# A change to a kernel

A Trainium2 kernel in raw Bass. Each change is traced through the code before it is run; then its result is given, and at the end why.

## The inputs

From the reference program:

~~~python
D_MODEL = 1024
BATCH = 1
SEQ = 256
DEPTH = 2
HEAD_DIM = 64
GRID_W = 64
Q_BLOCK = 128
EPS = 1e-6
NEG_BIG = -1e30
F_MIN = 1e-6
A_HEADS = 6
A_KV_HEADS = 2
ROPE_THETA = 10000.0
B_HEADS = 4
B_KEY_DIM = 64
B_CHUNK = 64
C_HEADS = 6
C_KV_HEADS = 2
C_BRANCHES = ((128, 1), (512, 4), (2048, 16))
D_FF = 2816
CONV_W = 3
A_W = A_HEADS * HEAD_DIM
B_W = B_HEADS * HEAD_DIM
B_K = B_HEADS * B_KEY_DIM
C_W = C_HEADS * HEAD_DIM
MIX_W = A_W + B_W + C_W
SPLITS = (A_W, A_KV_HEADS * HEAD_DIM, A_KV_HEADS * HEAD_DIM,
          B_K, B_K, B_K, B_W, B_W,
          C_W, C_KV_HEADS * HEAD_DIM, C_KV_HEADS * HEAD_DIM)
IN_W = sum(SPLITS)
CONV_CH = 512
CONV_K = 3
FOX_HEADS = 8
FOX_WIDTH = FOX_HEADS * HEAD_DIM
EVEN_IN = 3 * CONV_CH + 3 * FOX_WIDTH + FOX_HEADS
NSA_GROUPS = 4
NSA_HPG = 4
NSA_HEADS = NSA_GROUPS * NSA_HPG
NSA_WIDTH = NSA_HEADS * HEAD_DIM
NSA_KV = NSA_GROUPS * HEAD_DIM
CMP_LEN = 32
CMP_STRIDE = 16
SLC_LEN = 64
SLC_TOPN = 16
WINDOW = 512
SLC_QCHUNK = 16
def setup_inputs(seed=0):
    out = dict(first_inputs(seed))
    for name, value in second_inputs(seed + 1).items():
        if name != "x":
            out[name + "_2"] = value
    return out
def setup_inputs(seed=0):
    import zlib
    import numpy as np
    out = dict(_drawn_inputs(seed))
    spreads = {}
    factors = {'norm_g': 4.089,
     'a_q_norm': 8.0,
     'a_k_norm': 8.0,
     'b_out_norm': 8.0,
     'c_q_norm': 8.0,
     'c_k_norm': 8.0,
     'conv_b': 5.767,
     'ada_b_2': 5.015,
     'norm_g_2': 2.739,
     'even_q_g_2': 56.248,
     'even_k_g_2': 56.525,
     'odd_b_gate_2': 64.0,
     'odd_q_g_2': 47.817,
     'odd_k_g_2': 43.206,
     'odd_cmp_pos_2': 50.295,
     'rel_table_2': 26.28,
     'even_b_f_2': 30.912,
     'odd_cmp_w1_2': 3.312,
     'odd_cmp_w2_2': 2.738,
     'peer_w_q_2': 3.102,
     'peer_keys_2': 3.149,
     'peer_u_2': 3.807,
     'peer_v_2': 3.122}
    for name, (base, spread) in spreads.items():
        noise = np.random.default_rng([zlib.crc32(name.encode()), seed]).standard_normal(out[name].shape)
        drawn = base * np.exp(spread * noise) if base else spread * noise
        out[name] = jnp.asarray(drawn.astype(out[name].dtype))
    for name, factor in factors.items():
        out[name] = (out[name] * factor).astype(out[name].dtype)
    return out
~~~

## The kernel

This version passes the check below. Parts that the changes do not touch are left out, as marked.

~~~python
import math
from contextlib import ExitStack
import numpy as np
import concourse.bass as bass
from concourse import mybir
F32 = mybir.dt.float32
BF16 = mybir.dt.bfloat16
U32 = mybir.dt.uint32
ALU = mybir.AluOpType
ACT = mybir.ActivationFunctionType
AX = mybir.AxisListType
P = 128
D = 1024
T = 256
HD = 64
DC = D // P
TT = T // P
# ... lines 18 to 31 left out
PH, NK, TOPK = 8, 128, 16
# ... lines 33 to 39 left out
B_PEER = (B_FOX + U_FOX + U_PQ, B_FOX + U_FOX + U_PQ + 2 * NK + U_NSA + U_PQ)
B_NSA = B_PEER[0] + 2 * NK
FOX_ORDER = (6, 7, 8, 9, 12, 0, 1, 2, 3, 4, 5, 10, 11)
NSA_ORDER = (0, 1, 2, "w1", 3, 4, 5, 6, 7, 8, 10, 9)
NG = NK // RING
PAIRS = 64
HB = PH // 2
# ... lines 47 to 142 left out
def heads(w, hs):
    return np.concatenate([w[:, h * HD:(h + 1) * HD] for h in hs], 1)
def lay_out(x):
    A = np.asarray
# ... lines 147 to 193 left out
    for l in range(DEPTH):
# ... lines 195 to 198 left out
        tiles += [heads(bq, (h, h)) for h in range(4)]
        tiles += [heads(aq, (p, p + 3)) for p in range(3)] + [ak]
        tiles += [heads(cq, (p, p + 3)) for p in range(3)] + [ck]
# ... lines 202 to 228 left out
    jobs |= {k: [tile_unit(heads(w[:, :1024], pr)) for pr in pairs[2 * k - 4:2 * k - 2]] for k in range(2, 6)}
# ... lines 230 to 247 left out
    keys = np.zeros((DEPTH, P, 2, NK), f32)
# ... lines 249 to 251 left out
    u = g["peer_u_2"].reshape(DEPTH, NK, NK, DC, P)
    out["peer_u"] = np.ascontiguousarray(u.transpose(0, 2, 4, 3, 1)).reshape(DEPTH, NK, P, UNIT)
    v = g["peer_v_2"].reshape(DEPTH, NK, NK, D)
    out["peer_v"] = np.ascontiguousarray(v.transpose(0, 2, 1, 3))
    rows = np.empty((DEPTH, NK, NK, 2, D), f32)
    rows[:, :, :, 0] = g["peer_u_2"].reshape(DEPTH, NK, NK, D).transpose(0, 2, 1, 3)
    rows[:, :, :, 1] = out["peer_v"]
    out["peer_rows"] = rows.reshape(DEPTH * NK * NK, 2 * D)
    return out
def build(nc, io, out):
    ctx = ExitStack()
    with ctx:
        sb = lambda name, shape, dt=F32: ctx.enter_context(nc.sbuf_tensor(name, shape, dt))
        sems = {}
        def sem(name):
            if name not in sems:
                sems[name] = ctx.enter_context(nc.semaphore(name))
            return sems[name]
# ... lines 270 to 374 left out
        acts = arena[:, 0:NK * ND].rearrange("p (j t) -> p j t", t=ND)
        acts_g = arena[:, 0:NK * ND].rearrange("p (g k t) -> p g k t", k=RING, t=ND)
        rows = arena[:, NK * ND:NK * ND + ROWS * 2 * D].rearrange("p (b x) -> p b x", b=ROWS)
        tail = NK * ND + ROWS * 2 * D
# ... lines 379 to 383 left out
        top[0] = NK // 2 * ND
        qP = place(PH, T)
        sP = place(TT, PH, 2, NK)
        wk = place(2, NK)
# ... lines 388 to 396 left out
        assert top[0] <= NK * ND
        gsum = sb("gsum", [P, TT, PH])
        chT = sb("chT", [P, 5, ND])
        keysb = sb("keysb", [P, 2 * NK])
# ... lines 401 to 406 left out
        eid = keysb[:, 0:NR].bitcast(U32)
        row_gate = keysb[:, NR:2 * NR]
        dist = [b[:, 0:2 * P].bitcast(BF16).rearrange("p (t x) -> p t x", t=4) for b in (std, rstd)]
        HALF = NK // 2
        PARTS = 3
        extra_b = extra[:, :].bitcast(BF16)
        hot_r = extra_b[:, 0:8 * P].rearrange("p (b t x) -> p b t x", b=2, t=4)
        hot_c = extra_b[:, 8 * P:8 * P + 8 * PARTS * HALF].rearrange("p (b t s x) -> p b t s x", b=2, t=4, s=PARTS)
        staged = extra[0:NS, 0:D]
        tokens_in = lambda p, i: (sem(f"xn_in{i}"), 16 * (P // SETS[i][1]) * (p + 1))
        row_act = extra[:, 1280:1280 + NR]
        part_b = extra_b[:, 3072:3072 + ND]
        lev = [ctx.enter_context(nc.psum_tensor(f"lev{i}", [P, 1024], F32)) for i in range(2)]
        four = ctx.enter_context(nc.psum_tensor("banks", [P, 2048], F32))
        banks = [four[:, 512 * i:512 * (i + 1)] for i in range(4)]
        gate_banks = [[lev[k][:, :] for k in range(2)], [four[:, 1024 * k:1024 * (k + 1)] for k in range(2)]]
        S = lambda u: lev[u % 2][:, :].rearrange("p (h k) -> p h k", h=2)[:, :, 0:T]
        job = {}
        NATT = 12
        def plan(name, n, first=0):
            for i in range(first, first + n):
                job[name + (i,)] = len(job)
        def plan_attention(name, n, units=1, beside={}):
            for step in range(n + 4):
                for other in beside.get(step, ()):
                    plan(other, 1)
                if 0 <= step - 3 < n:
                    plan(("pt", *name), 1, step - 3)
                if 0 <= step - 4 < n and (step - 4) % units == 0:
                    plan(name, 1, (step - 4) // units)
        def plan_halves(o):
            for t in range(TT):
# ... lines 439 to 447 stand in the diff
        for l in range(DEPTH):
            if l == 0:
                plan(("norm", 0), 1)
            plan(("in", l), 7)
            plan(("statA", l), 2)
            plan(("in", l), 2, 7)
            plan(("statC", l), 2)
            plan(("rot", l), 2)
            plan(("in", l), 2, 9)
            plan_attention(("att", l), NATT, 1, {2: [("ob", l)], NATT: [("statB", l)]})
            plan(("out", l), 3)
            plan_halves(2 * l + 1)
            plan(("up", l), FC)
            plan(("down", l), 3)
            plan_halves(2 * l + 2)
        for k in FOX_ORDER:
            plan(("fin",), 1, k)
            if k == 0:
                plan(("statF",), 4)
        plan_attention(("attF",), 8)
        plan(("foxout",), 3)
        plan_halves(5)
        plan_keys(0)
        plan(("norm", 6), 1)
        beside = {3: [("kc", 1, 0), ("vc", 2, 0)], 4: [("statK", 1, 0)], 6: [("statN", 4, 0)], 8: [("statN", 2, 4)],
                  10: [("cs", 2, 0)], 9: [("ct", 1, 0)]}
        for k in NSA_ORDER:
            plan(("cmp",) if k == "w1" else ("nin",), 2 if k == "w1" else 1, 0 if k == "w1" else k)
            for name, n, first in beside.get(k, ()):
                plan((name,), n, first)
        plan_attention(("attN",), 32, 2)
        plan(("nsaout",), 3)
        plan_halves(7)
        plan_keys(1)
        bank_of = lambda *j: banks[job[j] % 4]
        filled = lambda *j: (sem(f"filled{job[j] % 4}"), job[j] // 4 + 1)
        freed = lambda *j: (sem(f"freed{job[j] % 4}"), job[j] // 4 + 1)
        PTb = lambda *j: bank_of("pt", *j)[:, :].rearrange("p (h c q) -> p h c q", h=2, c=2)
# ... lines 486 to 536 left out
        half_of = lambda t: slice(t * P, (t + 1) * P)
# ... lines 538 to 541 left out
        def counter(eng, chain):
            n = {}
            def seq(ins, signal=chain, value=None):
                if value is None:
                    n[signal] = n.get(signal, 0) + 1
                    ins.then_inc(sem(signal), 1)
                    eng.wait_ge(sem(signal), n[signal])
                else:
                    ins.then_inc(signal, 1)
                    eng.wait_ge(signal, value)
            return seq
        @ex.sync
        def _(sp):
# ... lines 555 to 559 left out
            def load_ada(k):
                for _ in range(min(k, EARLY - ada_n[0])):
# ... lines 562 to 564 left out
                    elif n >= 16:
# ... lines 566 to 580 left out
            for l in range(DEPTH):
                turns = iter(ADA_TURNS[l][1:])
                for k in range(0 if l else RING, U_LAYER):
# ... lines 584 to 595 left out
                    elif at - U_UP in (8, 13, 18):
# ... lines 597 to 599 left out
            def load_experts(p):
                for side in range(2):
                    base = B_PEER[p] + side * NK
                    groups = io[("peer_u", "peer_v")[side]][p].rearrange("(g k) p n -> g k p n", k=RING)
# ... lines 604 to 609 left out
            sp.dma_start(keysb[:, :], io["small"][:, 2 * P:4 * P]).then_inc(sem("keys_in"), 16)
# ... lines 611 to 616 left out
            for k in range(U_NSA + U_PQ):
                load_unit(io["stream_nsa"][k], B_NSA + k)
                if k == 6:
                    sp.wait_ge(sem("sums_y"), 1)
                    sp.dma_start(bias.rearrange("p h k -> p (h k)"), io["rel"]).then_inc(sem("rel_in"), 16)
                    sp.dma_start(keysb[:, :], io["small"][:, 4 * P:6 * P]).then_inc(sem("keys_in"), 16)
# ... lines 623 to 628 left out
        def _(pe):
            state = {"unit": -1, "pending": 0, "held": 0}
            def mm(o, lhsT, rhs, start=True, stop=True, signal=None, **kw):
                ins = nc.tensor.matmul(o, lhsT, rhs, start=start, stop=stop, **kw)
                if signal is not None:
                    ins.then_inc(signal, 1)
                elif state["pending"]:
                    ins.then_inc(sem("units_used"), 1)
                    state["pending"] -= 1
            def next_unit(hold=False):
                if hold:
                    state["held"] += 1
                elif state["unit"] >= 0:
# ... lines 642 to 647 left out
            def open_job(*j):
                if job[j] >= 4:
                    pe.wait_ge(freed(*j)[0], freed(*j)[1] - 1)
                return bank_of(*j)
            def norm_stat(o):
                b = open_job("norm", o, 0)
                for c in range(DC):
                    if c % 2 == 0:
                        pe.wait_ge(sem("sq_ready"), 4 * o + c // 2 + 1)
                    mm(b[:, 0:T], ones, sq[:, c], c == 0, c == DC - 1, filled("norm", o, 0)[0] if c == DC - 1 else None)
            def norm_part(o, t, chunks):
                b = open_job("norm", o, t) if 0 in chunks else bank_of("norm", o, t)
                for c in chunks:
                    if t == 0 and c == 6:
                        pe.wait_ge(sem("sq_half"), HALVED.index(o) + 1)
                    elif c % 2 == 0:
                        pe.wait_ge(sem("sq_ready"), 4 * o + c // 2 + 1)
                    mm(b[:, 0:P], ones, sq[:, c, half_of(t)], c == 0, c == DC - 1,
                       None if c < DC - 1 else filled("norm", o, t)[0])
            def last_tiles(o, src):
                w = [next_unit(), next_unit(hold=True)]
                for t in range(TT):
                    b = open_job("half", o, t)
                    for k in range(2):
                        for c in range(DC):
                            mm(b[:, k * P:(k + 1) * P], w[k][:, c], src[:, c, half_of(t)], c == 0, c == DC - 1,
# ... lines 674 to 677 left out
            def first_tiles(j, o):
                n = HALVED.index(o)
                b = open_job(*j)
                w = [next_unit(), next_unit(hold=True)]
                for t in range(TT):
                    for k in range(2):
                        for c in range(DC):
                            if k == 0:
                                pe.wait_ge(*((sem("h_ready"), DC * o + c + 1) if t else (sem("h_half"), DC * n + c + 1)))
                            mm(b[:, k * T + t * P:k * T + (t + 1) * P], w[k][:, c], hT[:, c, half_of(t)], c == 0, c == DC - 1,
# ... lines 688 to 690 left out
            def tile_T(b, k, src, signal, first=False, h0=0, before={}, order=range(DC)):
                w = next_unit()
                for i, c in enumerate(order):
                    for sv in before.get(c, ()):
                        pe.wait_ge(*sv)
                    if first:
                        pe.wait_ge(sem("h_ready"), h0 + c + 1)
                    mm(b[:, k * T:(k + 1) * T], w[:, c], src[:, c], i == 0, i == DC - 1,
                       signal if i == DC - 1 else None)
            def tile_nat(b, k, signal):
                w = next_unit()
                for t in range(TT):
                    for c in range(DC):
                        last = t == TT - 1 and c == DC - 1
                        mm(b[:, k * T + t * P:k * T + (t + 1) * P], hT[:, c, t * P:(t + 1) * P], w[:, c],
                           c == 0, c == DC - 1, signal if last else None)
            def stat(name, l, n, ready, value, src=sq):
                pe.wait_ge(sem(ready), value)
                for i in range(n):
                    b = open_job(name, l, i)
                    mm(b[:, :], blk, src[:, 2 * i:2 * i + 2], signal=filled(name, l, i)[0])
            def start_tiles():
                b = [open_job("in", 0, k) for k in range(4)]
                pe.wait_ge(sem("zero_set"), 1)
                for bank in b:
                    mm(bank[:, :], zero[:, :], xT[:, 0:2])
# ... lines 717 to 729 left out
            def level(l, k):
# ... lines 731 to 740 left out
                side = slice(0, HD) if k == 6 else slice(HD, P) if k == 7 else slice(0, P)
                out_ = lev[g % 2][:, :].rearrange("p (h t q) -> p h t q", h=4, t=TT)
                for h in range(4):
                    for t in range(TT):
                        s = 1 - t if k == 0 else t
                        mm(out_[:, h, t], kk[side, h, s * P:(s + 1) * P], qq[side, h, t * P:(t + 1) * P],
                           signal=sem("lev_filled") if h == 3 and t == 1 else None)
            def attention(name, us, u0, beside={}):
                n, jobs = len(us), 0
                for step in range(n + 4):
                    if step in beside:
                        beside[step]()
                    if step < n:
# ... lines 754 to 758 left out
                        for hh in range(2):
                            side = slice(hh * HD, (hh + 1) * HD)
                            mm(S(u)[:, hh, 0:nk], un.q[side], un.keys[side, 0:nk], stop=not f,
                               signal=sem("scores_filled") if hh and not f else None)
                        for hh in range(2 if f else 0):
                            mm(S(u)[:, hh, 0:nk], sel8[:, un.forget[hh]], cum[:, 0:nk], start=False,
                               signal=sem("scores_filled") if hh else None)
                    if 0 <= step - 3 < n:
# ... lines 767 to 770 left out
                        open_job(*turned)
# ... lines 772 to 776 left out
                    if 0 <= step - 4 < n:
# ... lines 778 to 780 left out
                        if un.first:
                            j = (*name, jobs)
                            jobs += 1
                            ob = open_job(*j)
                        if un.pre is not None:
                            mm(ob[:, 0:P], un.pre[0], un.pre[1], True, False)
                        for c in range(nc_):
                            for hh in range(2):
                                side = slice(hh * HD, (hh + 1) * HD)
                                end = hh and c == nc_ - 1
                                mm(ob[side, 0:P], un.v[:, c, side], pt[:, u % 2, hh, c],
# ... lines 792 to 794 left out
            for l in range(DEPTH):
# ... lines 796 to 799 left out
                for k in range(4 if l else 0):
# ... lines 801 to 803 left out
                    b = open_job("in", l, k)
                    tile_T(b, 0, hT, None, first=k == 0)
                    tile_T(b, 1, hT, filled("in", l, k)[0])
                for k in range(4, 11):
                    b = open_job("in", l, k)
# ... lines 809 to 822 left out
                    if k == 8:
                        stat("statC", l, 2, "sqC", l + 1)
                        pe.wait_ge(sem("normA"), l + 1)
                        for i in range(2):
                            b = open_job("rot", l, i)
                            mm(b[:, :], rot, rawA[:, 2 * i:2 * i + 2], signal=filled("rot", l, i)[0])
# ... lines 829 to 833 left out
                def outputs_B():
                    b = open_job("ob", l, 0)
                    for cc in range(2):
                        for t in range(TT):
                            for dd, (s, at) in enumerate(((1 - t, ATo), (t, ATd))):
                                for k in range(2):
                                    side = slice(k * HD, (k + 1) * HD)
                                    mm(b[side, cc * T + t * P:cc * T + (t + 1) * P], vB[:, s, cc, side], at[:, 2 * cc + k, t],
# ... lines 842 to 847 left out
                for k in range(3):
                    b = open_job("out", l, k)
# ... lines 850 to 853 left out
                for k in range(1, FC):
                    b = open_job("up", l, k)
# ... lines 856 to 858 left out
                for k in range(3):
                    b = open_job("down", l, k)
                    for j in range(2):
                        for c in range(FC):
                            at = (2 * k + j) * FC + c
                            if at % 8 == 0:
                                w = next_unit()
                            if k == 0 and j == 0:
                                pe.wait_ge(sem("z_ready"), l * FC + c + 1)
                            mm(b[:, j * T:(j + 1) * T], w[:, at % 8], zT[:, c], c == 0, c == FC - 1,
                               filled("down", l, k)[0] if j and c == FC - 1 else None)
                o = 2 * l + 2
                halves = [open_job("half", o, t) for t in range(TT)]
                for c in range(FC):
                    at = 6 * FC + c
                    if at % 8 == 0:
                        w = next_unit()
                    for t in range(TT):
                        mm(halves[t][:, 0:P], w[:, at % 8], zT[:, c, half_of(t)], c == 0, c == FC - 1)
                blocks = []
                for t in range(TT):
                    for c in range(FC):
                        at = 7 * FC + c
                        if t == 0:
                            if at % 8 == 0:
                                w = next_unit(hold=True)
                            blocks.append(w[:, at % 8])
                        mm(halves[t][:, P:2 * P], blocks[c], zT[:, c, half_of(t)], c == 0, c == FC - 1,
                           filled("half", o, t)[0] if c == FC - 1 else None)
                        if t and c == 7:
                            norm_part(o, 0, (6, 7))
# ... lines 890 to 911 stand in the diff
                base = B_PEER[p]
                for k in range(4):
                    pe.wait_ge(*freed("ps", p, 4 + k))
                for c in range(DC):
                    ins = nc.tensor.transpose(lev[0][0:NS, c * P:(c + 1) * P], hT[:, c, 0:NS], ident)
                ins.then_inc(sem("xn_filled"), 1)
                def gates_of(half, g, k):
                    q = (2 * p + half) * GATES + k
                    pe.wait_ge(sem("hot_rows"), g * (2 * GPG) + (q + 1))
                    pe.wait_ge(sem("hot_cols"), g * (2 * GPG) + (q + 1))
                    pe.wait_ge(sem("gates_used"), g * (2 * GPG) + (q + 1))
                    for t in range(4):
                        for i in range(PARTS):
                            ins = nc.tensor.matmul(gate_banks[half][k % 2][:, t * 256:t * 256 + HALF], hot_r[:, k % 2, t],
                                                   hot_c[:, k % 2, t, i], start=i == 0, stop=i == PARTS - 1)
                    ins.then_inc(sem("gates_filled"), 1)
                gate_at = {k * RING // GPG: k for k in range(2 * GPG)}
                def inputs(g0, g1, gates, beside={}):
                    n = 2 if gates else 1
                    with pe.Fori(0, (g1 - g0) // n) as g:
                        for k in range(n * RING):
                            u = base + g0 * RING + k
                            if k in beside:
                                beside[k]()
                            if gates and k in gate_at:
                                gates_of(0, g, gate_at[k])
                            pe.wait_ge(sem(f"unit_in{u % RING}"), g * (16 * n) + 16 * (u // RING + 1))
                            if k % 2 == 0:
# ... lines 940 to 947 left out
                def rows_of(b):
# ... lines 949 to 951 left out
                    for i, (t0, n) in enumerate(SETS):
                        w = HB * TOPK * n // P
                        for g in range(P // n):
                            h0 = HB * b + g * w // TOPK
                            mm_(lev[1][g * n:(g + 1) * n, 512 * i + P * b:512 * i + P * b + 3 * w].rearrange("p (o k) -> p o k", o=3),
                                ident[:, t0:t0 + n], chosen[:, 0, :, h0:h0 + w // TOPK].rearrange("p o h r -> p o (h r)"),
# ... lines 958 to 977 left out
                base2 = B_PEER[p] + NK
# ... lines 979 to 1006 left out
                state["unit"] += 2 * NK
                state["pending"] = 0
            def mm_(o, lhsT, rhs, signal=None):
                ins = nc.tensor.matmul(o, lhsT, rhs, start=True, stop=True)
                if signal is not None:
                    ins.then_inc(signal, 1)
            first_tiles(("fin", FOX_ORDER[0]), 4)
            for k in FOX_ORDER[1:]:
                b = open_job("fin", k)
# ... lines 1016 to 1018 left out
                elif k == 12:
# ... lines 1020 to 1023 left out
                if k == 0:
                    pe.wait_ge(sem("sqF"), 1)
                    for i in range(4):
                        b = open_job("statF", i)
                        mm(b[:, :], blk, sq[:, 2 * i:2 * i + 2], signal=filled("statF", i)[0])
# ... lines 1029 to 1033 left out
            for k in range(3):
                b = open_job("foxout", k)
# ... lines 1036 to 1041 left out
            def compress():
                pe.wait_ge(sem("pos_ready"), 1)
                for kv in range(2):
                    bm = open_job("cmp", kv)
                    pe.wait_ge(*freed("nin", kv))
                    for l in range(CMP_LEN):
# ... lines 1048 to 1052 left out
                        mm(bm[:, 0:9 * N_CMP], w[:, l % 8], x.unsqueeze(1).broadcast_to([P, 3, 3, N_CMP]), l == 0, last,
                           filled("cmp", kv)[0] if last else None)
            def compressed():
                pe.wait_ge(sem("w2_in"), 16)
                pe.wait_ge(sem("hid_ready"), 1)
                b = open_job("kc", 0)
                mm(b[:, 0:2 * N_CMP], w2bd[:, 0], hid[:, 0], signal=filled("kc", 0)[0])
                pe.wait_ge(sem("hidrep_ready"), 1)
                for c in range(2):
                    b = open_job("vc", c)
                    mm(b[:, 0:P], hidrep[:, c].rearrange("p h n -> p (h n)"), w2bd[:, 1], signal=filled("vc", c)[0])
            def stat_of_compressed():
                pe.wait_ge(sem("kcsq_ready"), 1)
                b = open_job("statK", 0)
                mm(b[:, 0:2 * N_CMP], blk, kcsq, signal=filled("statK", 0)[0])
            def stats(i0, i1, ready):
                pe.wait_ge(sem("sqN"), ready)
                for i in range(i0, i1):
                    b = open_job("statN", i)
                    mm(b[:, :], blk, sq[:, 2 * (i - i0):2 * (i - i0) + 2], signal=filled("statN", i)[0])
            def compressed_scores():
                pe.wait_ge(sem("kzc_ready"), 1)
                pe.wait_ge(sem("q_ready"), 1)
                for t in range(TT):
                    b = open_job("cs", t)
                    for c in range(8):
                        for hh in range(2):
                            i = 2 * c + hh
                            mm(b[:, i * 16:i * 16 + N_CMP], rawQ[:, c, t * P:(t + 1) * P], kzc[:, hh, c // 4],
                               signal=filled("cs", t)[0] if i == 15 else None)
            def compressed_probabilities():
                b = open_job("ct", 0)
                for t in range(TT):
                    pe.wait_ge(sem("pcs_ready"), t + 1)
                    for c in range(2):
                        mm(b[:, (2 * t + c) * P:(2 * t + c + 1) * P], pcs[:, t, 8 * c:8 * c + 8].rearrange("p h n -> p (h n)"),
                           ident, signal=filled("ct", 0)[0] if t and c else None)
            for k in NSA_ORDER:
# ... lines 1091 to 1093 left out
                b = open_job("nin", k)
# ... lines 1095 to 1097 left out
                elif k == 10:
                    tile_nat(b, 0, filled("nin", k)[0])
                else:
                    tile_T(b, 0, hT, None, first=k == 0, h0=48)
# ... lines 1102 to 1104 left out
                elif k == 4:
                    stat_of_compressed()
                elif k == 6:
                    stats(0, 4, 1)
                elif k == 8:
                    stats(4, 6, 2)
                elif k == 10:
# ... lines 1112 to 1119 left out
            for k in range(3):
                b = open_job("nsaout", k)
# ... lines 1122 to 1127 left out
        def _(act):
            seq = counter(act, "act_chain")
            A = nc.scalar.activation
            def wait(*sv):
                act.wait_ge(*sv)
            def norm(o):
                A(tiny[:, :], epsc[:, :], ACT.Sqrt).then_inc(sem("act_free"), 1)
                l, w = o // 2, o % 2
                def square(k, of, signal):
                    A(sq[:, 2 * k:2 * k + 2, of], xT[:, 2 * k:2 * k + 2, of], ACT.Square).then_inc(sem(signal), 1)
                def root(t, of):
                    wait(*filled("norm", o, t))
                    b = bank_of("norm", o, t)
                    A(std[:, of], b[:, 0:of.stop - of.start], ACT.Sqrt, bias=epsc[:, :], scale=1.0 / D)\
                        .then_inc(freed("norm", o, t)[0], 1)
                def shift(c, of, signal):
                    A(hT[:, c, of], hT[:, c, of], ACT.Identity, bias=mod[:, l, 3 * w, c:c + 1]).then_inc(sem(signal), 1)
# ... lines 1145 to 1165 left out
                square(3, half_of(0), "sq_half")
                root(0, half_of(0))
                for c in range(DC):
                    wait(sem("half_scaled"), 8 * n + c + 1)
                    shift(c, half_of(0), "h_half")
                    if c == 1:
                        wait(sem("x_ready"), 4 * (o - 1) + 4)
                        square(3, half_of(1), "sq_ready")
                root(1, half_of(1))
                for c in range(DC):
                    wait(sem("h_scaled"), 8 * o + c + 1)
                    shift(c, half_of(1), "h_ready")
            def values(v, b, signal):
                A(v, b[:, :].rearrange("p (i t c) -> p i t c", i=2, t=TT), ACT.Copy).then_inc(signal, 1)
            def drain(dst, *j):
                wait(*filled(*j))
                A(dst, bank_of(*j)[:, :], ACT.Copy).then_inc(freed(*j)[0], 1)
            def roots(dst, name, l, n):
                for i in range(n):
                    wait(*filled(name, l, i))
                    A(dst[:, 2 * i:2 * i + 2], bank_of(name, l, i)[:, :].rearrange("p (a t) -> p a t", a=2), ACT.Sqrt,
# ... lines 1187 to 1203 left out
            def attention(name, us, u0, beside={}):
# ... lines 1205 to 1209 left out
                        ends.append(filled(*name, jobs))
                        jobs += 1
                    else:
                        mids += 1
                        ends.append((sem("pv_mid"), mids))
                for step in range(n + 3):
                    if step in beside:
                        beside[step]()
                    if step < n:
                        u, nk = u0 + step, keys_of(us[step])
                        if not biased[u]:
                            wait(sem("max_ready"), u + 1 - sum(biased[:u]))
                        if step >= 4:
                            wait(*filled("pt", *name, step - 4))
                        for hh in range(2):
                            if biased[u]:
                                wait(sem("scores_read"), 2 * sum(biased[:u]) + hh + 1)
                                A(pr[:, u % 4, hh, 0:nk], sc[:, u % 2, hh, 0:nk], ACT.Exp, bias=nmax[:, u % 4, hh:hh + 1], scale=-1.0,
                                  accum_out=sums[:, u % 4, hh:hh + 1]).then_inc(sem("exp_ready"), 1)
                            else:
                                A(pr[:, u % 4, hh, 0:nk], S(u)[:, hh, 0:nk], ACT.Exp, bias=nmax[:, u % 4, hh:hh + 1],
                                  accum_out=sums[:, u % 4, hh:hh + 1]).then_inc(sem("exp_ready"), 1)
                    if 0 <= step - 3 < n:
                        u = u0 + step - 3
                        nc_ = keys_of(us[step - 3]) // P
                        wait(*filled("pt", *name, step - 3))
                        if step - 3 >= 2:
                            wait(*ends[step - 5])
# ... lines 1238 to 1255 stand in the diff
                    act.sem_inc(sem("act_freed"), 4)
                def exp_of(t, b):
                    wait(sem("gate_diff"), p * 4 + 2 * t + b + 1)
                    g = chosen[:, t, 2, HB * b:HB * (b + 1)]
                    A(g, g, ACT.Exp).then_inc(sem("gate_exp"), 1)
                exp_of(0, 0)
                wait(sem("xn_filled"), p + 1)
                for k in range(2):
                    A(staged[:, 512 * k:512 * (k + 1)], lev[0][0:NS, 512 * k:512 * (k + 1)], ACT.Copy).then_inc(sem("xn_staged"), 1)
                wait(sem("xn_staged"), 2 * (p + 1))
                for i, (t0, n) in enumerate(SETS):
                    for at in range(0, P, n):
                        act.dma_start(xn[i][at:at + n], staged[t0:t0 + n]).then_inc(sem(f"xn_in{i}"), 16)
                def gelu_of(g, k):
                    act.wait_ge(sem("act_filled"), (p * NG + g) * 4 + k + 1)
                    A(acts_g[:, g, 2 * k:2 * k + 2], banks[k][:, 0:2 * ND].rearrange("p (a t) -> p a t", a=2),
                      ACT.Gelu_apprx_tanh).then_inc(sem("act_freed"), 1)
                def weights(k0, k1):
                    for k in range(k0, k1):
                        n = p * NR + k
                        a = row_act[:, k:k + 1]
                        wait(sem("dotted"), n + 1)
                        A(a, a, ACT.Gelu_apprx_tanh).then_inc(sem("row_gelu"), 1)
                        wait(sem("row_gelu"), n + 1)
                        A(a, a, ACT.Copy, scale=row_gate[:, k:k + 1]).then_inc(sem("weighted"), 1)
                def hot_rows_of(step):
                    n = 2 * p * GATES + step
                    q = step % GATES
# ... lines 1284 to 1290 left out
                def choices():
                    for t in range(TT):
# ... lines 1293 to 1295 left out
                        A(chT[:, 0, at], src[:, 0, of], ACT.Copy, scale=-1.0).then_inc(sem("act_free"), 1)
                        A(chT[:, 1:3, at], src[:, 1:3, of], ACT.Copy).then_inc(sem("chosen_T"), 1)
# ... lines 1298 to 1325 left out
            for l in range(DEPTH):
# ... lines 1327 to 1339 left out
                for k in range(4, 11):
# ... lines 1341 to 1344 left out
                    elif k < 8:
                        drain(rawC[:, 2 * (k - 6):2 * (k - 6) + 2], "in", l, k)
                    elif k == 8:
                        wait(*filled("in", l, k))
                        values(vAC, bank_of("in", l, k), freed("in", l, k)[0])
                    elif k == 9:
                        wait(*filled("in", l, k))
                        values(vB.rearrange("p t i c -> p i t c"), bank_of("in", l, k), freed("in", l, k)[0])
                    else:
                        wait(*filled("in", l, k))
                        A(gB, bank_of("in", l, k)[:, :].rearrange("p (a t) -> p a t", a=2), ACT.Copy)\
# ... lines 1356 to 1371 left out
                def outputs_B():
                    wait(*filled("ob", l, 0))
                    ob = bank_of("ob", l, 0)[:, :].rearrange("p (a t) -> p a t", a=2)
                    seq(A(oB, ob, ACT.Copy))
# ... lines 1376 to 1378 left out
                def finish_B():
                    A(rsq[:, 0:2], bank_of("statB", l, 0)[:, :].rearrange("p (a t) -> p a t", a=2), ACT.Sqrt,
# ... lines 1381 to 1390 left out
                for k in range(FC):
# ... lines 1392 to 1395 left out
                    for hh in range(2):
                        n = hh * FC + k
                        A(cv[:, g % 4, hh], bank_of("up", l, k)[:, hh * T:(hh + 1) * T], ACT.Identity,
# ... lines 1399 to 1412 left out
            for k in FOX_ORDER:
                b = bank_of("fin", k)
                if k not in (4, 5, 12):
                    wait(*filled("fin", k))
                if k < 2:
                    A(cbT[:, 2 * k:2 * k + 2], pair(b), ACT.Copy).then_inc(freed("fin", k)[0], 1)
                elif k < 4:
                    A(prod[:, 2 * k - 4:2 * k - 2], pair(b), ACT.Copy).then_inc(freed("fin", k)[0], 1)
                elif 6 <= k < 10:
                    A(rawF[:, 2 * k - 12:2 * k - 10], pair(b), ACT.Copy).then_inc(freed("fin", k)[0], 1)
# ... lines 1423 to 1425 left out
                elif k == 12:
# ... lines 1427 to 1430 left out
                elif k >= 10:
                    values(vF[:, 2 * k - 20:2 * k - 18], b, freed("fin", k)[0])
                if k == 0:
                    for i in range(4):
                        wait(*filled("statF", i))
                        A(rsF[:, 2 * i:2 * i + 2], pair(bank_of("statF", i)), ACT.Sqrt, bias=epsc[:, :], scale=1.0 / HD)\
# ... lines 1437 to 1443 left out
            for t in range(TT):
                last = bias[:, :, P * (TT - 1 - t) + CMP_LEN - 1:T:CMP_STRIDE]
                A(cbias[:, t, :, 0:last.shape[-1]], last, ACT.Copy).then_inc(sem("cbias_ready"), 1)
            for k in NSA_ORDER:
                if k == "w1":
                    for kv in range(2):
                        wait(*filled("cmp", kv))
                        b = bank_of("cmp", kv)
                        seq(A(posb[:, kv:kv + 1], b[:, 2 * N_CMP:2 * N_CMP + 1], ACT.Copy))
# ... lines 1453 to 1456 left out
                    for c in range(2):
                        A(hidrep[:, c, :, 0:N_CMP], hid[:, 1, c].unsqueeze(1).broadcast_to([P, 8, N_CMP]), ACT.Copy)\
                            .then_inc(sem("hidrep_ready") if c else sem("act_free"), 1)
                    continue
                b = bank_of("nin", k)
# ... lines 1462 to 1469 left out
                if k < 2:
                    A(kvc[:, k, 0], b[:, 0:T].rearrange("p (n s) -> p s n", s=CMP_STRIDE), ACT.Copy).then_inc(sem("act_free"), 1)
                    A(kvc[:, k, 1], b[:, T:2 * T].rearrange("p (n s) -> p s n", s=CMP_STRIDE), ACT.Copy).then_inc(freed("nin", k)[0], 1)
                elif k < 6:
                    A(rawQ[:, 2 * k - 4:2 * k - 2], pair(b), ACT.Copy).then_inc(freed("nin", k)[0], 1)
                elif k < 8:
                    A(rawK[:, k - 6], pair(b), ACT.Copy).then_inc(freed("nin", k)[0], 1)
                else:
                    values(vN[:, k - 8], b, freed("nin", k)[0])
                if k == 3:
                    wait(*filled("kc", 0))
                    kb = bank_of("kc", 0)[:, 0:2 * N_CMP].rearrange("p (c n) -> p c n", c=2)
                    A(kcn, kb, ACT.Copy).then_inc(sem("kcn_ready"), 1)
                    seq(A(kcsq, kb, ACT.Square), *freed("kc", 0))
                    act.sem_inc(sem("kcsq_ready"), 1)
                    for c in range(2):
                        wait(*filled("vc", c))
                        A(vrep[:, c], bank_of("vc", c)[:, 0:P], ACT.Copy).then_inc(freed("vc", c)[0], 1)
                elif k == 4:
                    wait(*filled("statK", 0))
                    A(kcrs, bank_of("statK", 0)[:, 0:2 * N_CMP].rearrange("p (c n) -> p c n", c=2), ACT.Sqrt, bias=epsc[:, :],
                      scale=1.0 / HD).then_inc(freed("statK", 0)[0], 1)
                elif k == 5:
                    wait(*freed("nin", 5))
                    A(sq, rawQ, ACT.Square).then_inc(sem("sqN"), 1)
                elif k == 6:
                    for i in range(4):
                        wait(*filled("statN", i))
                        A(rsQ[:, 2 * i:2 * i + 2], pair(bank_of("statN", i)), ACT.Sqrt, bias=epsc[:, :], scale=1.0 / HD)\
                            .then_inc(freed("statN", i)[0], 1)
                elif k == 7:
                    wait(*freed("nin", 7))
                    A(sq[:, 0:4], rawK.rearrange("p a c t -> p (a c) t"), ACT.Square).then_inc(sem("sqN"), 1)
                elif k == 8:
                    wait(sem("q_ready"), 1)
                    for i in (4, 5):
                        wait(*filled("statN", i))
                        A(rsQ[:, 2 * (i - 4):2 * (i - 4) + 2], pair(bank_of("statN", i)), ACT.Sqrt, bias=epsc[:, :],
                          scale=1.0 / HD).then_inc(freed("statN", i)[0], 1)
            wait(*filled("ct", 0))
            A(pcT, bank_of("ct", 0)[:, :].rearrange("p (t c q) -> p t c q", t=TT, c=2), ACT.Copy).then_inc(freed("ct", 0)[0], 1)
# ... lines 1511 to 1514 left out
        def _(pool):
# ... lines 1516 to 1543 left out
            def fetch_rows(p):
                for k in range(NR):
# ... lines 1546 to 1550 left out
                    if k >= PACED:
                        pool.wait_ge(sem("units_used"), B_PEER[p] + NK + NK // 2 + (k - PACED) * (NK // 2 - 4) // (NR - PACED))
# ... lines 1553 to 1559 left out
        def _(dve):
            V = nc.vector
            seq = counter(dve, "dve_chain")
            def wait(*sv):
                dve.wait_ge(*sv)
# ... lines 1565 to 1597 left out
            def residual(o, name, l, which, beside=(0, 0, 0, 0), late=None):
                def add(b, k, of, w, signal):
                    for j in range(2):
                        c = 2 * k + j
                        V.scalar_tensor_tensor(out=xT[:, c, of], in0=b[:, j * w:(j + 1) * w],
                                               scalar=mod[:, l, which, c:c + 1], in1=xT[:, c, of],
                                               op0=ALU.mult, op1=ALU.add).then_inc(signal[0] if j else sem("x_half"), 1)
                    wait(*signal)
                def add_half(t):
                    wait(*filled("half", o, t))
                    add(bank_of("half", o, t), 3, half_of(t), P, freed("half", o, t))
                def scale(t, c, signal):
                    V.scalar_tensor_tensor(out=hT[:, c, half_of(t)], in0=xT[:, c, half_of(t)],
                                           scalar=gscale[:, o // 2, o % 2, c:c + 1], in1=rstd[:, half_of(t)],
                                           op0=ALU.mult, op1=ALU.mult).then_inc(sem(signal), 1)
                for k in range(3):
                    do_ada(beside[k])
                    wait(*filled(*name, k))
                    add(bank_of(*name, k), k, slice(0, T), T, freed(*name, k))
# ... lines 1617 to 1622 left out
                seq(V.reciprocal(rstd[:, half_of(0)], std[:, half_of(0)]))
# ... lines 1624 to 1629 left out
                seq(V.reciprocal(rstd[:, half_of(1)], std[:, half_of(1)]))
                for c in range(DC):
                    scale(1, c, "h_scaled")
            def attention(name, us, u0, projections=None, beside={}):
                n, jobs = len(us), 0
                projections = projections or [0] * n
                for step in range(n + 5):
# ... lines 1637 to 1663 left out
                    if 0 <= step - 5 < n and us[step - 5].last:
# ... lines 1665 to 1667 left out
                        seq(V.tensor_copy(us[step - 5].out, bank_of(*j)[:, 0:P]), *freed(*j))
# ... lines 1669 to 1696 left out
            for l in range(DEPTH):
# ... lines 1698 to 1703 left out
                for k in range(2):
                    wait(*filled("in", l, k))
                    b = bank_of("in", l, k)[:, :].rearrange("p (a t) -> p a t", a=2)
# ... lines 1707 to 1742 left out
                def rotary_A(i):
# ... lines 1744 to 1746 left out
                    seq(V.tensor_tensor(r2, bank_of("rot", l, i)[:, :].rearrange("p (a t) -> p a t", a=2), bc(sin), ALU.mult),
# ... lines 1748 to 1795 left out
                for k in range(FC):
                    g = l * FC + k
                    wait(sem("conv_mid"), 2 * (g + 1))
                    b = bank_of("up", l, k)
# ... lines 1800 to 1808 left out
                            seq(fin, freed("up", l, k)[0], freed("up", l, k)[1])
                        else:
                            seq(fin)
                    do_ada(ADA_TURNS[l][1 + k])
                if l == 0:
                    mods(0, 5, 6)
                residual(2 * l + 2, ("down", l), l, 5, ADA_TURNS[l][1 + FC:], lambda: mods(l + 1, 0, 6))
            def normed(raw, rs, gain):
                return V.scalar_tensor_tensor(out=raw, in0=raw, scalar=gain, in1=rs, op0=ALU.mult, op1=ALU.mult)
            picks = [0]
            def pick(ins, behind=1):
                ins.then_inc(sem("pick_chain"), 1)
                picks[0] += 1
                if picks[0] > behind:
                    dve.wait_ge(sem("pick_chain"), picks[0] - behind)
            def settle():
                dve.wait_ge(sem("pick_chain"), picks[0])
            def top16(v, i, x, w):
                for k in range(2):
                    pick(V.max(v[k][:, 0:8], x[k]))
                for k in range(2):
                    pick(V.max_index(i[k][:, 0:8], v[k][:, 0:8], x[k]))
                for k in range(2):
                    pick(V.match_replace(w[k], v[k][:, 0:8], x[k], -3e38))
                for k in range(2):
                    pick(V.max(v[k][:, 8:16], w[k]))
                for k in range(2):
                    pick(V.max_index(i[k][:, 8:16], v[k][:, 8:16], w[k]))
            def choose(p, t, b, beside, row=None):
# ... lines 1838 to 1844 stand in the diff
                          [sP[:, t, h, s] for s in range(2)], [wk[:, s] for s in range(2)])
                    if h == h0 + 1:
                        beside()
                    if row:
                        row()
                settle()
                pick(V.tensor_copy(pick_b[:, 0], siu[:, t, hs, 1].rearrange("p h x -> p x h")))
                first, second = sv[:, t, hs, 0], sv[:, t, hs, 1]
                for at, a0, na, nb in ((0, 0, 1, 16), (16, 1, 3, 8), (40, 4, 4, 4), (56, 8, 8, 1)):
                    pick(V.tensor_tensor(cand[:, :, at:at + na * nb].rearrange("p h (a b) -> p h a b", b=nb),
                                         first[:, :, a0:a0 + na].unsqueeze(3).broadcast_to([P, HB, na, nb]),
                                         second[:, :, 0:nb].unsqueeze(2).broadcast_to([P, HB, na, nb]), ALU.add),
                         0 if at == 56 else 1)
                for h in range(h0, h0 + HB, 2):
                    top16([cvv[:, t, h + k] for k in range(2)], [ciu[:, t, h + k] for k in range(2)],
                          [cand[:, h - h0 + k] for k in range(2)], [wk[:, k, 0:PAIRS] for k in range(2)])
                    if row:
                        row()
                pick(V.tensor_copy(pick_b[:, 1, 0:1], siu[:, t, hs, 0, 0:1].rearrange("p h x -> p x h")), 0)
                g = chosen[:, t, 2, hs]
                seq(V.tensor_tensor(g, cvv[:, t, hs], cvv[:, t, hs, 0:1].broadcast_to([P, HB, TOPK]), ALU.subtract), "gate_diff")
                at = ciu[:, t, hs].rearrange("p h r -> p r h")
                y, z, m, low = pick_f[:, 0], pick_f[:, 1], pick_u[:, 0], pick_u[:, 1]
                every = lambda v: v.unsqueeze(1).broadcast_to([P, TOPK, TOPK, HB])
                each = lambda v: v.unsqueeze(2).broadcast_to([P, TOPK, TOPK, HB])
                sum_of = lambda k: V.tensor_reduce(chosen[:, t, k, hs].rearrange("p h r -> p r h"),
                                                   hits[:, k].rearrange("p x r h -> p r h x"), AX.X, ALU.add)
                pick(V.tensor_copy(pick_b[:, 2], at))
                pick(V.tensor_tensor(pick_b[:, 1, 1:TOPK], siu[:, t, hs, 0, 1:TOPK].rearrange("p h x -> p x h"),
# ... lines 1874 to 1895 left out
            def expert_rows(p, b):
                wait(*freed("ps", p, 7))
                wait(sem("rows_chosen"), 2 * p + b + 1)
                first = 0
                for i, k in enumerate(SET_ROWS):
# ... lines 1901 to 1903 left out
                    pick(V.tensor_scalar(row_act[:, to], src[:, 0], float(p * NK * NK), None, ALU.add))
                    pick(V.tensor_copy(row_gate[:, to], src[:, 2]))
                    seq(V.scalar_tensor_tensor(out=eid[:, to], in0=src[:, 1], scalar=float(NK), in1=row_act[:, to],
# ... lines 1907 to 1999 left out
            seq(V.tensor_scalar(cum[R8], bank_of("fin", 12)[R8, 0:T], col("bf")[R8], None, ALU.add), *freed("fin", 12))
# ... lines 2001 to 2011 left out
            for i in range(2):
# ... lines 2013 to 2015 left out
                seq(V.tensor_tensor(x, x, pair(bank_of("fin", 4 + i)), ALU.mult), *freed("fin", 4 + i))
# ... lines 2017 to 2058 left out
            for t in range(TT):
                seq(V.tensor_tensor(gates[:, t], bank_of("nin", 10)[:, t * P:t * P + 48], col("bgate", None, 0, 48), ALU.add),
# ... lines 2061 to 2068 left out
            for t in range(TT):
                wait(*filled("cs", t))
                sco = bank_of("cs", t)[:, 0:T].rearrange("p (h n) -> p h n", h=NSA_H)[:, :, 0:N_CMP]
# ... lines 2072 to 2102 left out
~~~

## The check

Each version is built for the chip and then run in the instruction-level simulator with its race detector on. The run must end, and the outputs must be finite and agree with the reference within bounds. A version can fail by a data race, a semaphore race, a deadlock, NaN or inf, wrong values, a read of memory that it has not written, or a refusal by the build. The simulator fills memory that was never written with NaN and refuses most reads of bytes that still belong to an earlier tile.

## Change 1, to the kernel above

~~~diff
--- before.py
+++ after.py
@@ -439,9 +439,9 @@
                 plan(("half", o), 1, t)
                 plan(("norm", o), 1, t)
         def plan_keys(p):
-            plan(("pq", p), 3)
+            plan(("pq", p), 2)
             plan(("ps", p), 2)
-            plan(("pq", p), 1, 3)
+            plan(("pq", p), 2, 2)
             plan(("ps", p), 6, 2)
         KEY_JOBS = ((0, 0), (1, 0), (0, 1), (1, 1))
         key_job = lambda t, h, s: 2 * KEY_JOBS.index((t, h // 4)) + s
@@ -890,22 +890,27 @@
                     norm_part(o, t, range(6))
             def scores_of_keys(p):
                 pe.wait_ge(sem("keys_in"), 16 * (p + 1))
-                def scores(i):
+                def scores(i, heads=range(4)):
                     t, g = KEY_JOBS[i]
-                    pe.wait_ge(*freed("pq", p, 2 * g + 1))
-                    b = [open_job("ps", p, 2 * i + s) for s in range(2)]
-                    for j in range(4):
+                    pe.wait_ge(*freed("pq", p, 2 * g + heads[-1] // 2))
+                    if heads[0] == 0:
+                        for s in range(2):
+                            open_job("ps", p, 2 * i + s)
+                    elif i == 0:
+                        pe.wait_ge(sem("keys_early"), 2 * (p + 1))
+                    for j in heads:
                         for s in range(2):
                             side = slice(s * HD, (s + 1) * HD)
-                            mm(b[s][:, j * P:(j + 1) * P], qP[side, 4 * g + j, half_of(t)], keysb[side, s * NK:(s + 1) * NK],
-                               signal=filled("ps", p, 2 * i + s)[0] if j == 3 else None)
+                            mm(bank_of("ps", p, 2 * i + s)[:, j * P:(j + 1) * P], qP[side, 4 * g + j, half_of(t)],
+                               keysb[side, s * NK:(s + 1) * NK],
+                               signal=filled("ps", p, 2 * i + s)[0] if j == 3 else sem(f"keys_begun{s}") if j == heads[-1] else None)
                 first_tiles(("pq", p, 0), 5 + 2 * p)
                 for k in range(1, 4):
                     b = open_job("pq", p, k)
                     tile_T(b, 0, hT, None)
                     tile_T(b, 1, hT, filled("pq", p, k)[0])
-                    if k == 2:
-                        scores(0)
+                    if k < 3:
+                        scores(0, range(2 * k - 2, 2 * k))
                 for i in range(1, 4):
                     scores(i)
             def experts(p):
@@ -1238,18 +1243,19 @@
                         A(pt[:, u % 2, :, 0:nc_], PTb(*name, step - 3)[:, :, 0:nc_], ACT.Copy)\
                             .then_inc(freed("pt", *name, step - 3)[0], 1)
             def experts(p):
-                def scores(i):
+                def scores(i, h0=0, h1=4):
                     t, g = KEY_JOBS[i]
                     for s in range(2):
-                        wait(*filled("ps", p, 2 * i + s))
-                        A(sP[:, t, 4 * g:4 * g + 4, s], bank_of("ps", p, 2 * i + s)[:, :].rearrange("p (h k) -> p h k", h=4),
-                          ACT.Copy).then_inc(freed("ps", p, 2 * i + s)[0], 1)
+                        wait(*(filled("ps", p, 2 * i + s) if h1 == 4 else (sem(f"keys_begun{s}"), p + 1)))
+                        A(sP[:, t, 4 * g + h0:4 * g + h1, s],
+                          bank_of("ps", p, 2 * i + s)[:, h0 * P:h1 * P].rearrange("p (h k) -> p h k", k=NK),
+                          ACT.Copy).then_inc(freed("ps", p, 2 * i + s)[0] if h1 == 4 else sem("keys_early"), 1)
                 for k in range(4):
                     wait(*filled("pq", p, k))
                     A(qP[:, 2 * k:2 * k + 2], bank_of("pq", p, k)[:, :].rearrange("p (a t) -> p a t", a=2), ACT.Copy)\
                         .then_inc(freed("pq", p, k)[0], 1)
-                    if k == 2:
-                        scores(0)
+                    if 0 < k < 3:
+                        scores(0, 2 * k - 2, 2 * k)
                 for i in range(1, 4):
                     scores(i)
                 if p == 0:
@@ -1838,7 +1844,9 @@
                 h0 = HB * b
                 hs = slice(h0, h0 + HB)
                 for h in range(h0, h0 + HB):
-                    if h == h0:
+                    if t == 0 and h == 0:
+                        wait(sem("keys_early"), 2 * (p + 1))
+                    elif h == h0 or t == 0 and h == 2:
                         for s in range(2):
                             wait(*freed("ps", p, key_job(t, h, s)))
                     top16([sv[:, t, h, s] for s in range(2)], [siu[:, t, h, s] for s in range(2)],
~~~

### Trace

1. The hunks.
- H1, `plan_keys`: order becomes pq0, pq1, ps0, ps1, pq2, pq3, ps2..ps7. This alters `job`, hence `banks[job % 4]` and the `filled`/`freed` values.
- H2, PE `scores`: takes `heads`; waits `freed("pq", 2g + heads[-1]//2)`; opens the ps jobs only at head 0; waits `keys_early`; signals `keys_begun{s}`; called after k=1 (heads 0,1) and k=2 (heads 2,3).
- H3, ACT `scores`: copies columns `h0*P:h1*P` of banks ps0/ps1 into `sP`; waits `keys_begun{s}` or `filled`; signals `keys_early` or `freed`.
- H4, DVE `choose`: waits `keys_early` at t=0, h=0, and `freed("ps")` also at t=0, h=2.

2. Banks. Let J be the job number of pq0, banks relative to J%4.
- Before: pq0 0, pq1 1, pq2 2, ps0 3, ps1 0, pq3 1, ps2 2, ps3 3, ps4 0, ps5 1, ps6 2, ps7 3.
- After: pq0 0, pq1 1, ps0 2, ps1 3, pq2 0, pq3 1, ps2 2, ps3 3, ps4 0, ps5 1, ps6 2, ps7 3.
Twelve jobs either way; pq3, ps2..ps7 and all later jobs keep number and bank. `freed("ps", p, 4 + k)` and `freed("ps", p, 7)` in later code keep their values.

3. PE order for one p.
- first_tiles pq0 (bank 0), pq1 (bank 1), signals filled pq1.
- k=1: `scores(0, range(0, 2))`: `heads[-1] // 2` = 0, waits freed pq0. Opens ps0, ps1: `open_job` waits the release of jobs J-2 and J-1. Matmuls j=0,1; j=1 signals `keys_begun0`, `keys_begun1`.
- k=2: open pq2 waits `freed(pq2) - 1` = freed pq0, already met. `scores(0, range(2, 4))`: waits freed pq1, `heads[0]` = 2 and i == 0, so waits `keys_early >= 2(p+1)`. j=2 carries no signal of its own; j=3 signals filled ps0, ps1.
- k=3: pq3 waits freed pq1. No scores call.
- scores(1): (t,g)=(1,0), waits freed pq1, opens ps2, ps3 after freed ps0, ps1. scores(2), (3): g=1, wait `freed("pq", p, 2+1)`, as before.

4. Do the heads find their queries? ACT writes `qP[:, 2 * k:2 * k + 2]` and increments freed pq k on that copy. Heads 0,1 come from pq0, heads 2,3 from pq1, matching the waits of step 3. The later calls wait on pq `2g+1` only, exactly the old expression; scores(1) follows a PE wait on pq0 too, and pq2 before pq3 is unchanged.

5. ACT order: copy pq0; copy pq1; `scores(0, 0, 2)` waits `keys_begun{s} >= p+1`, increments `keys_early` twice; copy pq2; `scores(0, 2, 4)` waits filled ps0, ps1, increments freed; copy pq3; scores 1..3. Is there a cycle? PE's wait on `keys_early` needs ACT past filled pq1 and `keys_begun`, both signalled before it on PE. ACT's wait on filled pq2 needs PE's tiles of k=2, which precede PE's `keys_early` wait. PE's opening of ps0, ps1 needs jobs J-2, J-1 released. `plan_halves` gives half0, norm0, half1, norm1, so these are half1 (DVE `add_half`) and norm1 (ACT `root`). `first_tiles` already waits `h_ready` for t=1, which ACT's `shift` signals after `root(1, ...)`; half1 feeds that norm. The old code opened the same two banks with pq2 and ps0. No cycle results.

6. PSUM collision between PE heads 2,3 and ACT's early read? The Trainium skill, "PSUM — Partial Sum Buffer", states that two engines on one bank × quadrant collide even at disjoint columns. ACT reads columns 0:256 of banks 2, 3 only after `keys_begun{s}`, set by the j=1 matmul, the last write of that pass into bank s; the same page states matmuls complete in program order, so j=0 is done. PE writes columns 256:512 only after `pe.wait_ge(sem("keys_early"), 2 * (p + 1))`, which both early copies must reach. Between the two, PE writes bank 0 (pq2), which ACT has released. The late ACT read follows filled, set by j=3.

7. Two row tiles: s=0 uses partitions 0:64, s=1 uses 64:128, and each writes its own bank (`2 * i + s`), so different row tiles never share a bank. Every score matmul has start=True, stop=True; clearing bits leaves data, and nothing accumulates.

8. Semaphore counts. `keys_begun{s}`: `j == heads[-1]` without `j == 3` occurs only for heads (0,1), once per p per s; wait value p+1 gives 1, then 2. `keys_early`: two increments per p; PE and DVE wait on 2, then 4, always the full count, so no subset of increments meets it. The p=1 increments follow the whole layer between. `filled`/`freed` increments on each bank semaphore follow job order: bank 0: pq0, pq2, ps4; bank 2: ps0, ps2, ps6; each next fill is gated by `open_job`. The early copies do not touch `freed`. Three semaphores are added; the total cannot be formed from the printed lines.

9. The `pending` branch of `mm`. It increments `units_used` on the next unsignalled matmul. After k=1 the j=0 score matmuls may carry it, and after k=2 the j=2 ones; both come after the matmuls that read the retired unit. At k=1 the last tile matmul is signalled, but the seven earlier ones of each tile absorb pending counts. The body of `next_unit` (lines 642 to 647) is left out.

10. Earlier writes to `sP`. The first `sP` write now follows pq1 instead of pq2. `sP` is placed in `arena` above `NK // 2 * ND`, beside `qP`, which is first written after filled pq0. Who last used those bytes? The layouts of the attention buffers are left out. PE's pq0 matmuls follow `h_ready` of the new norm, downstream of the output projection and `last_tiles`; the old order between pq1 and pq2 added only freed of half1, and the early copy still follows PE's `open_job` on half1 and norm1. The ordering against earlier users is therefore not weaker.

11. DVE `choose`, t=0, b=0: h=0 waits `keys_early >= 2(p+1)`; reads `sP[:, 0, 0, s]`, h=1 reads head 1; both written by the early copies `sP[:, 0, 0:2, s]`. h=2: `h == h0 or t == 0 and h == 2` holds, `key_job(0, 2, s)` = s, waits freed ps0, ps1, covering heads 2,3. t=0, b=1: h=4 = h0, `key_job` = 4+s; h=2 never occurs. t=1: h0 = 0 or 4, jobs 2+s, 6+s, unchanged. The wait on freed ps0 could be passed by a later count, but that count is ordered after it by step 8.

12. Does DVE, now starting earlier, overwrite live bytes? It writes `sv`, `siu`, `wk` while PE runs pq2, pq3. `wk` is placed disjoint from `qP` and `sP` by `place`; the placement of `sv`, `siu` (lines 388 to 396) is left out, apparently by the same calls under `assert top[0] <= NK * ND`. The old code already let DVE run these writes during pq3, which reads the same `hT` and weight ring as pq2. The `beside()` call at h=1 now runs before freed ps0; its body is left out. For t=0, b=0 it precedes any gate work of this p. The `pick_chain` spacing is unchanged.

13. Shapes. `[:, h0 * P:h1 * P]` rearranged with k=NK=128 gives [128, 2, 128] or [128, 4, 128], equal to `sP[:, t, h0:h1, s]`. ScalarE reading fp32 PSUM into SBUF is legal; matmul outputs are 128 columns.

14. Weighing. No certain fault shows in the printed lines. The riskiest new access is PE's write of heads 2,3 into banks ACT is reading, closed by `pe.wait_ge(sem("keys_early"), 2 * (p + 1))`; next is DVE's read of `sP` heads 2,3, closed by the added `t == 0 and h == 2` wait. The remaining risk sits in the omitted `beside()` and the semaphore total. The forecast is a pass.

Verdict before the run: it passes the check (chance of passing: 82 in 100).

### Result

The version passed the check. It also gave the right result on a Trainium2 chip.

## Why change 1 passed

A near version failed with a data race:

~~~text
PsumBankConflict: PSUM bank conflict (core 0): PE WRITE(banks) and the earlier Activation READ(banks) both use PSUM bank 5, partitions 0-31, and nothing orders them: the earlier instruction is Activation instruction #475 and engine PE is only synchronized with Activation instructions through #474.
Prior Instruction I-10009 : ACT Activation wait:S[keys_begun0]>=1 out=[dt.float32@arena_set+12288:[[32768, 128], [256, 2], [1, 128]]] in=[dt.float32@banks_set+512:[[2048, 128], [1, 256]], 0, 1, 0] func=ActivationFunctionType.Copy  update:S[keys_early]++1
[cut]
~~~

From that version to this one:

~~~diff
--- before.py
+++ after.py
@@ -897,4 +897,6 @@
                         for s in range(2):
                             open_job("ps", p, 2 * i + s)
+                    elif i == 0:
+                        pe.wait_ge(sem("keys_early"), 2 * (p + 1))
                     for j in heads:
                         for s in range(2):
~~~

The change splits the filling of the ps0 and ps1 banks into two passes. ScalarE copies heads 0,1 (columns 0:256) between them, and TensorE then writes heads 2,3 into columns 256:512 of the same banks.

The deciding rule comes from the Trainium skill, "PSUM — Partial Sum Buffer": two engines on one bank × quadrant collide even at disjoint columns. The message applies the same rule by bank and partitions.

The line that keeps it right is `pe.wait_ge(sem("keys_early"), 2 * (p + 1))`. Each early copy increments `keys_early` once, so the value is reached only when both have finished.

The near version lacks that line. Its I-10009 waits `keys_begun0>=1`, reads 256 columns at `banks_set+512` and increments `keys_early`: the early copy for p=0, s=0. TensorE was synchronized only through #474, likely the pq1 copy, which `freed("pq", p, 2 * g + heads[-1] // 2)` covers. The copy #475 is the next instruction and stays uncovered. The message is cut before the TensorE instruction; it is likely the j=2, s=0 score matmul.

The same copy and matmul stand in the passing version, ordered by that wait. Before the change, each bank was read once, after `filled`. A run of the near version on a chip is not shown; the skill page gives `PSUM_COLLISION` and wrong reads if the accesses overlap.

The trace in hindsight. The forecast was right. Step 6 decided it, naming the bank rule and the `keys_early` wait that the near version lacks.

Step 9 miscounts: "the seven earlier ones of each tile". `tile_T(b, 0, hT, None)` leaves eight matmuls unsignalled and the second tile seven, fifteen in all. This has no bearing on the outcome.

Steps 9, 10 and 12 rested on left-out lines: `next_unit`, the arena layouts, `beside()`. Step 12's placement of `sv` and `siu` ("apparently") was a guess.

The pass settles the semaphore total of step 8, since the build accepted three more, and shows no race or cycle from the earlier `sP` writes or the earlier `beside()` call.

To carry over. When a PSUM bank is filled in two passes and another engine reads the first part in between, check that the second pass waits for every early read to complete; disjoint columns of one bank × quadrant do not make the accesses safe.
